# A change to a kernel

A Trainium2 kernel in Tile. Each change is traced through the code before it is run; then its result is given, and at the end why.

## The inputs

From the reference program:

~~~python
D_MODEL = 1024
BATCH = 1
SEQ = 2048
DEPTH = 1
DEC_BATCH = 8
DEC_SEQ = 16
PAST_LEN = 1024
CHUNK = 64
Q_BLOCK = 128
D_MIX = D_MODEL
SB_WIDTH = D_MIX // 2
SB_HEAD_DIM = 64
SB_HEADS = SB_WIDTH // SB_HEAD_DIM
HG_WIDTH = D_MIX - SB_WIDTH
HG_HEAD_DIM = 128
HG_HEADS = HG_WIDTH // HG_HEAD_DIM
SPLIT_WIDTHS = [SB_WIDTH] * 4 + [HG_WIDTH] * 4
D_IN = sum(SPLIT_WIDTHS)
DEEPNORM_ALPHA = (2 * DEPTH) ** 0.25
DEEPNORM_BETA = (8 * DEPTH) ** -0.25
LN_EPS = 1e-5
RMS_EPS = 1e-6
kernel_name = "stickbreak_hgrn2_deepnorm_stream_step"
_first_inputs = setup_inputs
_narrow_inputs = setup_inputs
~~~

The reference program's inputs, by name, type and shape:

~~~text
x_prompt: float32 [1, 2048, 1024]
x_sample: float32 [8, 16, 1024]
cache_k: float32 [1, 8, 8, 1024, 64]
cache_v: float32 [1, 8, 8, 1024, 64]
state_s: float32 [1, 8, 4, 128, 128]
w_in: float32 [1, 1024, 4096]
w_out: float32 [1, 1024, 1024]
lb_logits: float32 [2, 512]
hgrn_norm_g: float32 [1, 512]
ln_g: float32 [1, 1024]
ln_b: float32 [1, 1024]
~~~

## The kernel

This version passes the check below. Parts that the changes do not touch are left out, as marked.

~~~python
from contextlib import ExitStack
import numpy as np
import concourse.bass as bass
import concourse.tile as tile
from concourse import mybir
from concourse._compat import with_exitstack
F32 = mybir.dt.float32
F32R = mybir.dt.float32r
U8 = mybir.dt.uint8
AF = mybir.ActivationFunctionType
ALU = mybir.AluOpType
PSUM = bass.MemoryType.PSUM
DRAM = bass.MemoryType.DRAM
P = 128
DM = 1024
KT = DM // P
T = 2048
NB, TS = 8, 16
PAST = 1024
H, DH = 8, 64
HG, DG = 4, 128
ALPHA = 2.0 ** 0.25
LN_EPS = 1e-5
RMS_EPS = 1e-6
LEVELS = (1, 2, 4, 8, 16, 32, 64)
BLK = 32
C0 = -2
W0 = 6
WL = 3
I0 = 2
PRE = 2
NL = LEVELS.index(BLK)
TW = 384
TX = T + P
CW = 512
PASSES = ((0, 8), (8, 12), (12, 16))
NP = H // 2
HRATE = 1.0
SRATE = 0.9
CRATE = 2
ORATE = 0.9
QA, KA, VA, GA, QH, FH, IH, GH = (512 * i for i in range(8))
def constants():
    i = np.arange(P)
    s, t = i[:, None], i[None, :]
    x = s ^ t
    lev = np.stack([(s < t) & (x >= m) & (x < 2 * m) for m in LEVELS[:NL]] + [s == t], 1)
    f = lambda a: np.ascontiguousarray(a, dtype=np.float32)
    c = {
        "ident": f(s == t),
        "ntri": f(np.where(t < s, 0.0, -2.0 ** 66)),
        "levels": f(lev),
        "tri16": f(np.arange(TS)[None, :] < (i % TS)[:, None]),
        "hmask": f((i // TS)[:, None] == np.arange(H)[None, :]),
    }
    return c
@with_exitstack
def stream_step_kernel(ctx: ExitStack, tc: tile.TileContext, x_prompt, x_sample, cache_k, cache_v, state_s,
# ... lines 59 to 62 left out
    ctx.enter_context(tc.manual_schedule())
    mm, act, dve, pool, dma = nc.tensor.matmul, nc.scalar, nc.vector, nc.gpsimd, nc.sync
    ALLOC = lambda name, bufs=1, **k: tc.tile_pool(name=name, bufs=bufs, **({} if "space" in k and k["space"] == DRAM
                                                                             else {"reuse_waits": "tile"}), **k)
    f32 = lambda ap: ap.bitcast(F32)
    cst = ctx.enter_context(ALLOC("cst"))
    scr = ctx.enter_context(ALLOC("scr", space=DRAM))
    ident = cst.tile([P, P], F32, name="ident")
    dma.dma_start(ident, ident_d)
    identr = cst.tile([P, P], F32R, name="identr")
    ntri = cst.tile([P, P], F32R, name="ntri")
    ones = cst.tile([P, P], F32R, name="ones")
    pool.memset(f32(ones), 1.0)
    lev = cst.tile([P, NL + 1, P], U8, name="lev")
    hmask = cst.tile([P, H], F32, name="hmask")
    qT_d = scr.tile([4, P, TX], F32, name="qT_d")
    kT_d = scr.tile([4, P, TX], F32, name="kT_d")
    gT_d = scr.tile([4, P, TX], F32, name="gT_d")
    zn_d = scr.tile([NB * (TS * H * P + TS)], F32, name="zn_d")
    ks_d = scr.tile([P, 512], F32, name="ks_d")
    vs_d = scr.tile([P, 512], F32, name="vs_d")
    v_d = scr.tile([T, 512], F32, name="v_d")
    mx_d = [scr.tile([P, TX], F32, name=f"mx_d{e}") for e in range(KT)]
    nhalf = cst.tile([P, 4], F32, name="nhalf")
    pool.memset(nhalf, -0.5)
    vecs = cst.tile([P, 12], F32, name="vecs")
    lb = cst.tile([P, HG], F32, name="lb")
    oml = cst.tile([P, HG], F32, name="oml")
    ng = vecs[:, 8:12]
    def copy(eng, dst, src):
        if eng is act:
            act.copy(dst, src)
        elif eng is pool:
            pool.tensor_scalar(dst, src, 1.0, None, ALU.mult)
        else:
            eng.tensor_copy(dst, src)
    def split(eng_hi, eng_lo, hi, lo, src):
        copy(eng_hi, hi, src)
        eng_lo.tensor_tensor(lo, src, f32(hi), ALU.subtract)
    late = []
    def defer(fn, n=2):
        late.append([n, fn])
    def tick():
        for d in late:
            d[0] -= 1
        while late and late[0][0] <= 0:
            late.pop(0)[1]()
    def rsqrt(dst, src, scale, eps):
        pool.tensor_scalar(dst, src, scale, eps, ALU.mult, ALU.add)
        pool.tensor_tensor(dst, dst, nhalf[:, :dst.shape[1]], ALU.pow)
    def bc(ap, n):
        return ap.unsqueeze(2).to_broadcast([ap.shape[0], ap.shape[1], n])
    LZ = 3
    LS = 2
    SB = 2 * LZ + 2
    PB = 4
    GO = 1
    jobs = [(p, b0, b1) for b0, b1 in PASSES for p in range(NP)]
    units = []
    first = {}
    for job, (p, b0, b1) in enumerate(jobs):
        first[job] = len(units)
        for qb in range(b0, b1):
            first.setdefault((p, qb // 4), len(units))
            nk = (qb + 1) * P
            for lo in range((nk - 1) // CW * CW, -1, -CW):
                units.append((job, qb, lo, min(lo + CW, nk), lo + CW >= nk, lo == 0))
    NU = len(units)
    NS = 90
    SH0 = pool
    SH1 = dve
    KE = pool
    WE = dve
    SE = dve
    Ks, Vs, Qs, Gs, Os, U = {}, {}, {}, {}, {}, {}
    todo = {}
    later, later2, later3 = [], [], []
    def at(step, fn):
        todo.setdefault(max(step, -LZ - 9), []).append(fn)
    def load_k(job, i):
        p, b0, b1 = jobs[job]
        c = (b1 - 1) // 8 - i
        if c < 0:
            return
        if i == 0:
            Ks[job] = (stk if job else wn).tile([P, T], F32, name="kst", tag="kst" if job else "wh")
        cs = slice(c * 1024, min((c + 1) * 1024, b1 * P))
        dma.dma_start(Ks[job][:, cs], kT_d[p][:, cs])
    def load_v(job, i):
        p, b0, b1 = jobs[job]
        c = (b1 - 1) // 8 - i
        if c < 0:
            return
        if i == 0:
            Vs[job] = stk.tile([P, 16, P], F32, name="vst", tag="vst")
        v0, v1 = c * 8, min((c + 1) * 8, b1)
        dma.dma_start(Vs[job][:, v0:v1], v_d[v0 * P:v1 * P, p * P:(p + 1) * P].rearrange("(b p) c -> p b c", p=P))
    def load_q(p, g):
        if p == g == 0:
            Qs["pre"] = wn.tile([P, 2, 512], F32, name="qr", tag="wl")
        q = Qs["pre"][:, g] if p == 0 and g < 2 else qk.tile([P, 512], F32, name="qr", tag="qr", bufs=3)
        dma.dma_start(q, qT_d[p][:, g * 512:(g + 1) * 512])
        Qs[(p, g)] = q
    hg_ctx, wn_ctx = ExitStack(), ExitStack()
    wn = wn_ctx.enter_context(ALLOC("wn", side="right"))
    with ExitStack() as ph:
        E = lambda *a, **k: ph.enter_context(ALLOC(*a, **k))
        R = lambda *a, **k: hg_ctx.enter_context(ALLOC(*a, side="right", **k))
# ... lines 171 to 177 left out
        st = [[stp.tile([P, P], F32, name=f"st{h}_{j}") for j in range(3)] for h in range(HG)]
        pp = E("pp", 2, space=PSUM)
        pt = R("pt", 2, space=PSUM)
        psc = R("psc", 2, space=PSUM)
        pho = R("pho", 2, space=PSUM)
        x_s = x_sample.rearrange("b t d -> (b t) d")
        TILES = {0: [(0, 384), (384, 384), (768, 384)], 1: [(0, 384), (384, 384), (768, 256)]}
        def tok0(half, t):
            return T if half == 0 and t >= 1024 else half * 1024 + t
        def spans(half, t0, n):
            if half == 0 and t0 + n > 1024:
                return [(0, t0, 1024 - t0), (1024 - t0, T, t0 + n - 1024)]
            return [(0, half * 1024 + t0, n)]
        A = [(KA, 0), (QA, 0), (VA, 0), (GA, 0), (VA, 2), (KA, 1), (QA, 1), (GA, 1),
             (KA, 2), (QA, 2), (GA, 2), (KA, 3), (QA, 3), (GA, 3)]
        order = []
        for half in range(2):
            a = list(A)
            take = [3, 3, 2, 6]
            for h in range(HG):
                if h % 2 == 0:
                    order.append((half, IH, h))
                order += [(half, sec, h) for sec in (FH, QH, GH)]
                order += [(half, *a.pop(0)) for _ in range(take[h])]
        wide = lambda sec: sec in (VA, IH)
        loads = []
        for i, (half, sec, j) in enumerate(order):
            for c in range(2 if wide(sec) else 1):
                loads.append((i, c))
        raws = {}
        nload = [0]
        def load_raw(upto):
            while nload[0] < len(loads) and nload[0] < upto:
# ... lines 211 to 213 left out
                if wide(sec):
                    r = wp.tile([P, 4, 2 * P], F32, name="wr", tag="wr")
                    dma.dma_start(r, w_in[0][c * 512:(c + 1) * 512, c0:c0 + 2 * P].rearrange("(k p) c -> p k c", p=P))
                else:
                    r = wp.tile([P, KT, P], F32, name="wr", tag="wr")
# ... lines 219 to 225 left out
        def split_w(i):
# ... lines 227 to 230 left out
            hi = (wn if w else wp).tile([P, KT, m * P], F32R, name="wh", tag="wh", bufs=1 if w else 2)
            lo = (wn if w else wp).tile([P, KT, m * P], F32R, name="wl", tag="wl", bufs=1 if w else 2)
            for c in range(m):
                load_raw(first_load[i] + c + 1)
                r = raws.pop((i, c))
                n = 4 // m
                for e in range(2):
                    ks, kr = slice(4 * c + n * e, 4 * c + n * e + n), slice(n * e, n * e + n)
                    split(act, dve if i == 0 and e else pool, hi[:, ks], lo[:, ks], r[:, kr])
            wts[i] = hi, lo
        xT = {}
        xraw = {}
        def load_x(half, b):
            if b >= (9 if half == 0 else 8) or (half, b) in xraw:
                return
            r = xr.tile([P, DM], F32, name=f"x{half}_{b}", tag="x")
            t = tok0(half, b * P)
            dma.dma_start(r, x_s if t == T else x_prompt[0, t:t + P, :])
            xraw[(half, b)] = r
        def prep_x(half, i):
            t0, n = TILES[half][i]
            xh = xt.tile([P, KT, TW], F32R, name="xh", tag=f"xh{i}")
            xl = xt.tile([P, KT, TW], F32R, name="xl", tag=f"xl{i}")
            xT[i] = xh, xl
            for b in range(t0 // P, (t0 + n) // P):
# ... lines 256 to 258 left out
                for k4 in range(2):
                    ps = pt.tile([P, 4, P], F32, name="xT", tag="pt")
# ... lines 261 to 267 left out
        def pe_T(i, o, n, w):
            (wh, wl), (xh, xl) = w, xT[i]
            for k in range(KT):
                mm(o, wh[:, k], xh[:, k, :n], start=k == 0, stop=False)
                mm(o, wh[:, k], xl[:, k, :n], start=False, stop=False)
                mm(o, wl[:, k], xh[:, k, :n], start=False, stop=k == KT - 1)
                if k in (2, 5):
                    yield
        def pe_N(i, o, b, w):
            (wh, wl), (xh, xl) = w, xT[i]
            ts = slice(b * P, (b + 1) * P)
            for k in range(KT):
                mm(o, xh[:, k, ts], wh[:, k], start=k == 0, stop=False)
                mm(o, xh[:, k, ts], wl[:, k], start=False, stop=False)
                mm(o, xl[:, k, ts], wh[:, k], start=False, stop=k == KT - 1)
                if k == 3:
                    yield
        def silu_to(dst, o, n, scalar=None):
            sg = ev.tile([P, TW], F32, name="sg", tag="sg", bufs=1)
            act.activation(sg[:, :n], o, AF.Sigmoid)
            if scalar is None:
                dve.tensor_tensor(dst, o, sg[:, :n], ALU.mult)
            else:
                dve.scalar_tensor_tensor(dst, o, scalar, sg[:, :n], ALU.mult, ALU.mult)
        def evac_T(half, sec, j, i, o, n, hg):
# ... lines 293 to 301 left out
            else:
                e = ev.tile([P, TW], F32, name="ev", tag="ev", bufs=3)
# ... lines 304 to 312 left out
        def k_natural(half, j, t0, n, e):
            nb = n // P
            ps = pt.tile([P, 4, P], F32, name="kn", tag="pt")
            for b in range(nb):
                nc.tensor.transpose(ps[:, b], e[:, b * P:(b + 1) * P], ident)
            kn = ev.tile([P, 3, P], F32, name="kn", tag="kn")
            act.copy(kn[:, :nb], ps[:, :nb])
            defer(lambda: k_store(half, j, t0, n, kn))
        def k_store(half, j, t0, n, kn):
            for a, c, m in spans(half, t0, n):
                b0, bn = a // P, m // P
                if c == T:
                    dma.dma_start(ks_d[:, j * P:(j + 1) * P], kn[:, b0])
                    continue
                for hh in range(2):
                    dma.dma_start(k_prompt[0, 0, 2 * j + hh, c:c + m].rearrange("(b p) d -> p b d", p=P),
                                  kn[:, b0:b0 + bn, hh * DH:(hh + 1) * DH])
        def evac_N(half, sec, j, i, b, o, hg):
            t = TILES[half][i][0] + b * P
            if sec == IH:
                for c in range(2):
                    dve.tensor_copy(hg[c][:, t // P], o[:, c * P:(c + 1) * P])
                return
            vt = ev.tile([P, 256], F32, name="vt", tag="kn")
            act.copy(vt, o)
            defer(lambda: v_store(j, tok0(half, t), vt))
        def v_store(j, r0, vt):
            if r0 == T:
                dma.dma_start(vs_d[:, j * P:j * P + 256], vt)
                return
            dma.dma_start(v_d[r0:r0 + P, j * P:j * P + 256], vt)
            v3 = vt.rearrange("t (h d) -> t h d", d=DH)
            dma.dma_start(v_prompt[0, 0, 2 * j:2 * j + 4, r0:r0 + P].rearrange("h t d -> t h d"), v3)
        def hgrn(half, h, hg, t0, nch):
# ... lines 347 to 353 left out
            if smp:
                s0 = xr.tile([P, NB, P], F32, name="s0", tag="x")
                dma.dma_start(s0, state_s[0, :, h].rearrange("b d e -> d b e"))
            kS = hw.tile([P, TW], F32, name="kS", tag="kS")[:, :n]
            dve.tensor_scalar(kS, f, -1.0, 1.0, ALU.mult, ALU.add)
            sc = hw.tile([P, 3, P], F32, name="sc", tag="sc")
            dp = hw.tile([P, TW], F32, name="dp", tag="kN")[:, :n]
            dh = hw.tile([P, TW], F32R, name="dh", tag="dh")[:, :n]
            dl = hw.tile([P, TW], F32R, name="dl", tag="dl")[:, :n]
# ... lines 363 to 366 left out
            def scores(k):
                ps = psc.tile([P, 4, P], F32, name="ps", tag="ps")
                for c in range(k):
                    mm(ps[:, c], ch(kS, c), ch(q, c), start=True, stop=True)
                return ps[:, :k]
            tot = f
            tot16 = None
            for li, m in enumerate(LEVELS):
# ... lines 375 to 377 left out
                else:
                    ps = psc.tile([P, 4, P], F32, name="ps", tag="ps")
# ... lines 380 to 383 left out
                def keep_scores():
                    if m < BLK:
                        dve.copy_predicated(sc[:, :k], lev[:, li:li + 1].to_broadcast([P, k, P]), ps)
                        return
                    for s0_ in range(0, P, 2 * m):
                        dve.tensor_copy(sc[s0_:s0_ + m, :k, s0_ + m:s0_ + 2 * m], ps[s0_:s0_ + m, :k, :m])
# ... lines 390 to 396 left out
                nt = hw.tile([P, TW // 2 // m], F32, name=f"tot{m}", tag=f"tot{m}")[:, :nn // (2 * m)]
# ... lines 398 to 406 left out
            ps = psc.tile([P, 4, P], F32, name="ps", tag="ps")[:, :nch]
# ... lines 408 to 410 left out
            pk = pt.tile([P, 4, P], F32, name="pk", tag="pt")
            for c in range(nch):
                nc.tensor.transpose(pk[:, c], ch(kS, c), ident)
            kN = hw.tile([P, 3, P], F32, name="kN", tag="kN")
            act.copy(kN[:, :nch], pk[:, :nch])
            if smp:
                qz = xr.tile([P, NB, P], F32, name="qz", tag="x")
# ... lines 418 to 421 left out
            po = pho.tile([P, 4, P], F32, name="po", tag="po")
            pu = pt.tile([P, 4, P], F32, name="pu", tag="pt")
# ... lines 424 to 426 left out
            tmp = hw.tile([P, 2, P], F32, name="stt", tag="stt")
# ... lines 428 to 442 left out
            if smp:
                c = npr
                mm(po[:, c], sc[:, c], iv(c), start=True, stop=False)
                for b in range(NB):
                    mm(po[:, c], qz[:, b], s0[:, b], start=False, stop=b == NB - 1)
            ms = hw.tile([P, 4], F32, name="ms", tag="ms")
            mo = hw.tile([P, 3, P], F32, name="mo", tag="mo")
            for c in range(nch):
                act.activation(mo[:, c], po[:, c], AF.Square, accum_out=ms[:, c:c + 1])
            yield
            rs = hw.tile([P, 4], F32, name="rs", tag="rs")
            rsqrt(rs[:, :nch], ms[:, :nch], 1.0 / DG, RMS_EPS)
            yield
            on = hw.tile([P, 3, P], F32, name="on", tag="on", bufs=1)
            dve.tensor_tensor(on[:, :nch], po[:, :nch], bc(rs[:, :nch], P), ALU.mult)
            yield
            pq = pt.tile([P, 4, P], F32, name="pq", tag="pt")
            for c in range(nch):
                nc.tensor.transpose(pq[:, c], on[:, c], ident)
            dve.tensor_tensor(mo[:, :nch], pq[:, :nch], g.rearrange("p (c t) -> p c t", t=P), ALU.mult)
            mf = mo.rearrange("p c t -> p (c t)")
            for a, c, m in spans(half, t0, n):
                defer(lambda a=a, c=c, m=m: dma.dma_start(mx_d[4 + h][:, c:c + m], mf[:, a:a + m]), 2)
            if half == 1 and t0 + n == 1024:
                dma.dma_start(s_prompt[0, 0, h], st[h][(c0 // 3 + 3 * half + 1) % 3])
            if smp:
# ... lines 469 to 472 left out
                for b in range(NB):
                    if b % 4 == 0:
                        pb = psc.tile([P, 4, P], F32, name="pb", tag="ps")
                        mm(pb, kN[:, npr], iz[:, b:b + 4], start=True, stop=True)
                    o = npr * P // TS + b
                    dve.scalar_tensor_tensor(s0[:, b], s0[:, b], tot16[:, o:o + 1], pb[:, b % 4], ALU.mult, ALU.add)
                defer(lambda: dma.dma_start(s_sample[0, :, h].rearrange("b d e -> d b e"), s0), 2)
        def small():
            levf = xr.tile([P, NB, P], F32, name="levf", tag="x")[:, :NL + 1]
            dma.dma_start(levf, levels_d)
            dma.dma_start(hmask, hmask_d)
            vraw = xr.tile([12, P], F32, name="vraw", tag="x")
            dma.dma_start(vraw[0:8, :], lb_logits.rearrange("r (h p) -> (r h) p", p=P))
            dma.dma_start(vraw[8:12, :], hgrn_norm_g[0].rearrange("(h p) -> h p", p=P))
            nt_raw = xr.tile([P, P], F32, name="nt_raw", tag="x")
# ... lines 488 to 492 left out
            pv = pt.tile([P, 512], F32, name="pv", tag="pt")
            nc.tensor.transpose(pv[:, :12], vraw, ident[:12, :12])
            dve.tensor_copy(vecs, pv[:, :12])
            mx = cst.tile([P, HG], F32, name="lbmx")
            ee = cst.tile([P, 2, HG], F32, name="lbe")
            den = cst.tile([P, HG], F32, name="lbd")
# ... lines 499 to 506 left out
        chains = []
        credit = [0.0]
        def step_chain():
            if not chains:
                return False
            g = chains.pop(0)
            done = next(g[1], 0) == 0
            if not done:
                chains.insert(min(1, len(chains)), g)
            return True
        RATE = HRATE
        prep = []
        def run_prep(n):
            while prep and n:
                if next(prep[0], 0) == 0:
                    prep.pop(0)
                else:
                    n -= 1
        def weave(rate):
            tick()
            run_prep(1)
            credit[0] = min(credit[0] + rate, 2.0)
            while credit[0] >= 1.0 and step_chain():
                credit[0] -= 1.0
        def drain(upto):
            while any(c[0] <= upto for c in chains):
                step_chain()
                tick()
        def gen1(g):
            for _ in g:
                yield 1
# ... lines 538 to 548 left out
        for i, (half, sec, j) in enumerate(order):
            hg = None
            if sec == IH:
                drain(4 * half + j - 2)
                for c in range(2):
                    ihs[j + c] = hp.tile([P, 9, P], F32, name="hi", tag="hi", bufs=3)
                hg = [ihs[j], ihs[j + 1]]
            elif sec in (FH, QH, GH):
                if sec == FH:
                    drain(4 * half + j - 2)
                    hgs[j] = {a: hp.tile([P, 3 * TW], F32, name=f"h{a}", tag=f"h{a}") for a in "qfg"}
                    hgs[j]["i"] = ihs[j]
                hg = hgs[j]
            w = wts.pop(i)
            last = i + 1 < len(order) and order[i + 1][0] != half
            if i == len(order) - 1:
                load_k(0, 0)
# ... lines 566 to 571 left out
            for ti, (t0, n) in enumerate(TILES[half]):
                if wide(sec):
                    for b in range(n // P):
                        ps = pp.tile([P, 512], F32, name="pj", tag="pj")
# ... lines 576 to 580 left out
                else:
                    ps = pp.tile([P, 512], F32, name="pj", tag="pj")
                    o = ps[:, :n]
                    for _ in pe_T(ti, o, n, w):
                        weave(RATE)
                    if i == 1 and ti == 0:
                        next(consts, None)
                    for a in pend:
                        k_natural(*a)
                    pend = []
                    kn = evac_T(half, sec, j, ti, o, n, hg)
                    if kn:
                        pend.append(kn)
                    weave(RATE)
                if ti == (i == 0):
                    split_w(i + 1)
                elif ti == 1 and i + 2 < len(order):
                    load_raw(first_load[i + 2] + 2)
                if last:
                    prep.append(gen1(prep_x(1, ti)))
            if i == 0:
                next(consts)
            if sec == GH:
                for t0, n in TILES[half]:
                    chains.append((4 * half + j, gen1(hgrn(half, j, hg, t0, n // P))))
        for a in pend:
            k_natural(*a)
        for _ in range(4):
            tick()
    with ExitStack() as ph:
        E = lambda *a, **k: ph.enter_context(ALLOC(*a, **k))
        stk = E("stk", 2)
        qk = E("qk", 2)
        row = E("row", 2)
        fix = E("fix")
        wtp = E("wtp", 4)
        pz = E("pz", 2, space=PSUM)
        one = []
        smp_ctx = ExitStack()
        skr = smp_ctx.enter_context(ALLOC("skr"))
        tri16 = fix.tile([P, TS], F32, name="tri16")
        dma.dma_start(tri16, tri16_d)
        NK = 4
        keeps = [fix.tile([P, CW + 1], F32, name=f"keep{i}") for i in range(NK)]
        for t in keeps:
            pool.memset(t[:, CW:CW + 1], 1.0)
        SC = DH ** -0.5
        cnt = [0]
        def new_keep(ks):
            cnt[0] += 1
            return ks[cnt[0] % len(ks)]
        def scan(kp, wd, carry, pr):
            kr = kp[:, CW - wd:CW + 1][:, ::-1]
            by = one[0].to_broadcast([P, wd + 1]) if one else kr
            dve.tensor_tensor_scan(pr[:, CW - wd:CW + 1][:, ::-1], kr, by, carry, ALU.mult, ALU.bypass)
        def load_g(p, g):
            gt = qk.tile([P, 512], F32, name="gt", tag="gt", bufs=3)
            dma.dma_start(gt, gT_d[p][:, g * 512:(g + 1) * 512])
            Gs[(p, g)] = gt
        for job, (p, b0, b1) in enumerate(jobs):
            n0 = first[job] - LZ
            for i in range(2):
                if job:
                    at(n0 - 5 + 2 * i, lambda j=job, i=i: load_k(j, i))
                at(n0 + i if job else -99, lambda j=job, i=i: load_v(j, i))
            for g in range(b0 // 4, b1 // 4):
                n1 = first[(p, g)] - LZ
                if job:
                    at(n1 - 4, lambda p=p, g=g: load_q(p, g))
                at(n1 + GO if job else -99, lambda p=p, g=g: load_g(p, g))
        def z_part(u):
            if u >= NU or u < 0:
                return
            job, qb, lo, hi, top, bot = units[u]
            wd = hi - lo
            q, k = Qs[(jobs[job][0], qb // 4)], Ks[job]
            q0 = qb % 4 * P
            zs = [pz.tile([P, CW], F32, name="z", tag="pz") for _ in range(2)]
            if top:
                for z in zs:
                    mm(z[:, wd - P:wd], identr, ntri, start=True, stop=False, skip_group_check=True)
            for a, z in enumerate(zs):
                r = slice(a * DH, (a + 1) * DH)
                mm(z[:, :wd], q[r, q0:q0 + P], k[r, lo:hi], start=not top, stop=True, skip_group_check=True)
            for a, z in enumerate(zs):
                s = row.tile([P, CW], F32, name="s", tag="s", bufs=SB)
                act.activation(s[:, :wd], z[:, :wd], AF.Sigmoid, scale=SC)
                kp = new_keep(keeps)
                if a == 0 or u >= NS:
                    act.activation(kp[:, CW - wd:CW], z[:, :wd], AF.Sigmoid, scale=-SC)
                else:
                    later.append(lambda kp=kp, s=s: KE.tensor_scalar(kp[:, CW - wd:CW], s[:, :wd], -1.0, 1.0,
                                                                     ALU.mult, ALU.add))
                U[(u, a)] = [s, kp]
        def s_part(u, a):
            if u >= NU or u < 0:
                return
            job, qb, lo, hi, top, bot = units[u]
            wd = hi - lo
            s, kp = U[(u, a)]
            pr = row.tile([P, CW + 1], F32, name="pr", tag="pr", bufs=PB)
            scan(kp, wd, 1.0 if top else U[(u - 1, a)][1], pr)
            pool.tensor_tensor(s[:, :wd], s[:, :wd], pr[:, CW - wd + 1:CW + 1], ALU.mult)
            U[(u, a)] = [s, pr[:, CW - wd:CW - wd + 1]]
        WT = {}
        def t_part(u, a):
            if u < 0:
                return
            job, qb, lo, hi, top, bot = units[u]
            nw = hi - lo
            pt_ = pw.tile([P, 512], F32, name="wt", tag="pw")
            th = wtp.tile([P, 512], F32, name="wh", tag="wh")
            for x in range(0, nw, P):
                nc.tensor.transpose(pt_[:, x:x + P], U[(u, a)][0][:, x:x + P], ident)
            copy(act, th[:, :nw], pt_[:, :nw])
            WT[(u, a)] = th
        def c_part(u):
            if u < 0 or u >= NU:
                return
            job, qb, lo, hi, top, bot = units[u]
            p = jobs[job][0]
            if top:
                Os[p] = pa.tile([P, 512], F32, name="po", tag="po")
            o, v, n = Os[p], Vs[job], (hi - lo) // P
            th = [WT.pop((u, a)) for a in range(2)]
            for x in range(n):
                for a in range(2):
                    r = slice(a * DH, (a + 1) * DH)
                    mm(o[r, :P], v[:, lo // P + x, r], th[a][:, x * P:(x + 1) * P],
                       start=top and x == 0, stop=bot and x == n - 1)
            if bot:
                finish(p, qb)
        mos = {}
        def finish(p, qb):
            po, gt, e = Os.pop(p), Gs[(p, qb // 4)], qb % 2
            if e == 0:
                mos[p] = qk.tile([P, 2, P], F32, name="mo", tag="mo", bufs=3)
            mo = mos[p]
            later.append(lambda: dve.tensor_tensor(mo[:, e], po[:, :P], gt[:, qb % 4 * P:(qb % 4 + 1) * P], ALU.mult))
            def store():
                dma.dma_start(mx_d[p][:, (qb - 1) * P:(qb + 1) * P], mo)
                done.add((p, qb // 2))
            if e:
                defer(store, 4)
        def sample_init():
            dma.dma_start(qs, qT_d[:, :, T:].rearrange("a p t -> p a t"))
            dma.dma_start(ks, kT_d[:, :, T:].rearrange("a p t -> p a t"))
            yield
            load_ks(0, 1)
            dma.dma_start(vs, vs_d)
            dma.dma_start(gs, gT_d[:, :, T:].rearrange("a p t -> p a t"))
            for t in qbd:
                pool.memset(t, 0.0)
            for _ in range(I0):
                yield
            for g in range(2):
                zn = px.tile([P, 4, P], F32, name="zn", tag="px")
                for i in range(4):
                    a = slice(g * DH, g * DH + DH)
                    mm(zn[:, i], qs[a, i], ks[a, i], start=True, stop=True)
                s = sk.tile([P, CW], F32, name="ss", tag="ss", bufs=2)
                act.activation(s.rearrange("p (h t) -> p h t", t=P), zn, AF.Sigmoid, scale=SC)
# ... lines 743 to 745 left out
            for h in range(H):
                o = (h % 2 * 4 + h // 2) * P
                dma.dma_start(snc[h * TS:(h + 1) * TS], zv[:, :, o:o + TS].rearrange("b t s -> t b s"))
            later.append(lambda: pool.tensor_tensor(snc, snc, tri16.unsqueeze(1).to_broadcast([P, NB, TS]), ALU.mult))
        kraws, vraws = {}, {}
        def load_ks(b, c):
            if b >= NB:
                return
            t = skr.tile([P, 4, H, DH], F32, name="kr", tag="kr", bufs=2)
            dma.dma_start(t, cache_k[0, b, :, c * CW:(c + 1) * CW].rearrange("h (p j) d -> p j h d", j=4))
            kraws[(b, c)] = t
        def load_vs(b, c, jh):
            t = sk.tile([P, H, 2, DH], F32, name="vr", tag="vr", bufs=4)
            dma.dma_start(t, cache_v[0, b, :, c * CW:(c + 1) * CW].rearrange(
                "h (p j) d -> p h j d", j=4)[:, :, 2 * jh:2 * jh + 2])
            vraws[(b, c, jh)] = t
        rows = {}
        def sample_k(b, c):
            qb = qbd[b % 2]
            cs = slice(b * TS, (b + 1) * TS)
            if c == 1:
                for a, eng in ((0, act), (1, dve)):
                    copy(eng, qb[a * DH:(a + 1) * DH, :, a * TS:(a + 1) * TS], qs[a * DH:(a + 1) * DH, :, cs])
                sn = sk.tile([P, P], F32, name="sn", tag="sn")
                pool.memset(sn, 0.0)
                pool.tensor_copy(sn[:, cs], snc[:, b])
                rows[b] = sn
            load_ks(*((b, 0) if c == 1 else (b + 1, 1)))
            kr = kraws.pop((b, c))
            ks_ = []
            for p in range(4):
                pk = px.tile([P, 4, P], F32, name="pk", tag="px")
                for j in range(4):
                    nc.tensor.transpose(pk[:, j], kr[:, j, 2 * p:2 * p + 2].rearrange("p h d -> p (h d)"), ident)
                kt = sk.tile([P, 4, P], F32, name="kt", tag="kt", bufs=4)
                act.copy(kt, pk)
                ks_.append(kt)
                yield
            yield
            zs = px.tile([P, 4, P], F32, name="zs", tag="px")
            for p in range(4):
                mm(zs[32 * p:32 * p + 32], qb[:, p], ks_[p], start=True, stop=True)
            yield
            s = sk.tile([P, CW], F32, name="ss", tag="ss", bufs=2)
# ... lines 790 to 794 left out
        def row_keep(s, wd, name):
            kp = skeeps[name]
            SE.tensor_scalar(kp[:, CW - wd:CW], s, -1.0, 1.0, ALU.mult, ALU.add)
            return kp
        def row_scan(kp, wd, carry):
            pr = sk.tile([P, CW + 1], F32, name="spr", tag="spr", bufs=2)
            scan(kp, wd, carry, pr)
            return pr
        def w_t(w, nj, tag, bufs):
            pt_ = px.tile([P, 4, P], F32, name="swt", tag="px")
            for j in range(nj):
                nc.tensor.transpose(pt_[:, j], w[:, j], ident)
            wt_ = sk.tile([P, nj, P], F32, name=tag, tag=tag, bufs=bufs)
            copy(act, wt_, pt_[:, :nj])
            return wt_
        so = {}
        def sample_r(b, c):
            s = rows.pop((b, c))
            kp = row_keep(s, CW, 0)
            if c == 1:
                sn = rows.pop(b)
                kn = row_keep(sn, P, 1)
            yield
            yield
            if c == 1:
                pn = row_scan(kn, P, 1.0)
                rows["carry"] = pn[:, CW - P:CW - P + 1]
                wn = sk.tile([P, 1, P], F32, name="swn", tag="swn")
# ... lines 823 to 828 left out
            w = sk.tile([P, 4, P], F32, name="sw", tag="sw", bufs=2)
# ... lines 830 to 833 left out
        def sample_v(b, c):
            w = rows.pop("w")
            if c == 1:
                rows["tn"] = w_t(rows.pop("n"), 1, "swN", 1)
            yield
            rows[("t", c)] = w_t(w, 4, "swT", 3)
            yield
            yield
            if c == 1:
                return
            tn, t1, t0 = rows.pop("tn"), rows.pop(("t", 1)), rows.pop(("t", 0))
            blocks = [(tn[:, 0], lambda p: vs[:, p * P:(p + 1) * P])]
            for cc, t in ((1, t1), (0, t0)):
                for j in range(4):
                    v = vraws.pop((b, cc, j // 2)) if j % 2 else vraws[(b, cc, j // 2)]
                    blocks.append((t[:, j], lambda p, v=v, j=j: v[:, 2 * p:2 * p + 2, j % 2]))
            o = so[b] = px.tile([P, P], F32, name="so", tag="px")
            for n, (t, v) in enumerate(blocks):
                for p in range(4):
                    r = slice(32 * p, 32 * p + 32)
                    mm(o[r], t[:, r], v(p), start=n == 0, stop=n == len(blocks) - 1)
                if n in (2, 4, 6):
                    if b + 1 < NB:
# ... lines 857 to 861 left out
        def sample_o(b):
            om = sk.tile([P, P], F32, name="om", tag="om")
            act.copy(om, so.pop(b))
            yield
            yield
            pse = px.tile([P, 4, 2, TS], F32, name="pse", tag="px")
            nc.tensor.transpose(pse.rearrange("q p a t -> q (p a t)"), om, ident)
            def gate():
                for a in range(2):
                    r = slice(a * DH, (a + 1) * DH)
                    dve.tensor_tensor(ms_[r, :, b * TS:(b + 1) * TS], pse[r, :, a],
                                      gs[r, :, b * TS:(b + 1) * TS], ALU.mult)
            later.append(gate)
            yield
        def all_samples():
# ... lines 877 to 882 left out
            for n in range(len(seq) + 3):
                live = []
                if n >= 3 and seq[n - 3][1] == 0:
                    live.append(sample_o(seq[n - 3][0]))
                for lag, stage in ((2, sample_v), (1, sample_r), (0, sample_k)):
                    if 0 <= n - lag < len(seq):
                        live.append(stage(*seq[n - lag]))
                while live:
                    live = [g for g in live if next(g, 0) is None]
                    yield
            for p in range(4):
                dma.dma_start(mx_d[p][:, T:], ms_[:, p])
        done = set()
        credit = [0.0]
        def run_later():
            now = later[:]
            later[:], later2[:], later3[:] = later2[:], later3[:], []
            for fn in now:
                fn()
        def run_steps(n0, n1, guest, rate):
            for n in range(n0, n1):
                for fn in todo.pop(n, []):
                    fn()
                for i in range(2):
                    run_later()
                    s_part(n + LS, i)
                    if 0 <= n < NU:
                        t_part(n, i)
                    if i == 1:
                        z_part(n + LZ)
                        c_part(n - 1)
                    tick()
                    if n >= -LZ:
                        credit[0] += rate
                    while credit[0] >= 1:
                        next(guest, None)
                        credit[0] -= 1
        def last_chains():
            while step_chain():
                yield
        run_steps(-LZ - 9, 0, last_chains(), CRATE)
        while step_chain():
            tick()
        for _ in range(4):
            tick()
        hg_ctx.close()
        pw = E("pw", 2, space=PSUM)
        px = E("px", 2, space=PSUM)
        pa = E("pa", 1, space=PSUM)
        one.append(E("pone", 1, space=PSUM).tile([P, 1], F32, name="one"))
        dve.memset(one[0], 1.0)
        sk = smp_ctx.enter_context(ALLOC("sk"))
        gs = sk.tile([P, 4, P], F32, name="gs")
        ks = sk.tile([P, 4, P], F32, name="ks")
        vs = sk.tile([P, 512], F32, name="vs")
        snc = sk.tile([P, NB, TS], F32, name="snc")
        ms_ = sk.tile([P, 4, P], F32, name="ms_")
        skeeps = [sk.tile([P, CW + 1], F32, name="skp0"), sk.tile([P, CW + 1], F32, name="skp1")]
        for t in skeeps:
            pool.memset(t[:, CW:], 1.0)
        qs = sk.tile([P, 4, P], F32, name="qs")
        qbd = [sk.tile([P, 4, 32], F32, name=f"qbd{i}") for i in range(2)]
        at(first[1], wn_ctx.close)
        def new_rows(h):
            for src, dst in ((ks_d, k_sample), (vs_d, v_sample)):
                dma.dma_start(dst[0, :, h], src[:, h * DH:(h + 1) * DH].rearrange("(b t) d -> b t d", t=TS))
        for h in range(H):
            at(NS + 4 * h, lambda h=h: new_rows(h))
        guest = all_samples()
        credit[0] = C0
        run_steps(0, NS, guest, SRATE)
        for _ in guest:
            run_later()
        smp_ctx.close()
# ... lines 957 to 960 left out
        woh = wo.tile([P, KT, DM], F32R, name="woh")
        wol = wo.tile([P, KT, DM], F32R, name="wol")
        lng = wo.tile([P, DM], F32, name="lng")
        lnb = wo.tile([P, DM], F32, name="lnb")
        xs_f = x_sample.rearrange("b t d -> (b t) d")
        ysf = y_sample.rearrange("b t d -> (b t) d")
        L = {}
        BLKS = [16] + list(range(16))
        def ready(k):
            return BLKS[k] == 16 or all((p, BLKS[k] // 2) in done for p in range(NP))
        def out_load(k):
            if k >= len(BLKS) or k in L or not ready(k):
                return
            blk = BLKS[k]
            ms = []
            for hf in range(2):
                m = pools[0].tile([P, 4, P], F32, name="mt", tag=f"mt{hf}")
                for e in range(4):
                    dma.dma_start(m[:, e], mx_d[4 * hf + e][:, blk * P:(blk + 1) * P])
                ms.append(m)
            L[k] = {"m": ms}
        def out_x(k):
            if k not in L or "x" in L[k]:
                return
            blk = BLKS[k]
            x = pools[1].tile([P, DM], F32, name="xr", tag="xr", bufs=3)
            dma.dma_start(x, xs_f if blk == 16 else x_prompt[0, blk * P:(blk + 1) * P, :])
            L[k]["x"] = x
        def out_split(k, hf):
            if k not in L or hf in L[k]:
                return
            mh = pools[0].tile([P, 4, P], F32R, name="mh", tag=f"mh{hf}")
            ml = pools[0].tile([P, 4, P], F32R, name="ml", tag=f"ml{hf}")
            split(act, pool, mh, ml, L[k]["m"][hf])
            L[k][hf] = mh, ml
        def out_mm(k, ps, e, cs):
            mh, ml = (t[:, e % 4] for t in L[k][e // 4])
            mm(ps, mh, woh[:, e, cs], start=e == 0, stop=False)
            mm(ps, mh, wol[:, e, cs], start=False, stop=False)
            mm(ps, ml, woh[:, e, cs], start=False, stop=e == KT - 1)
        def add(k, bs, c, cs, ps):
            x = L[k]["x"]
            if k == len(BLKS) - 1:
                add_x(x, bs, c, cs, ps)
            else:
                later.append(lambda: add_x(x, bs, c, cs, ps))
        def out_first():
            raw = {}
            def load(e):
                if e < KT:
                    raw[e] = io.tile([P, DM], F32, name="wor", tag="xr", bufs=3)
                    dma.dma_start(raw[e], w_out[0, e * P:(e + 1) * P, :])
# ... lines 1013 to 1017 left out
            bs = io.tile([P, 2, 6], F32, name="bs", tag="bs")
            ps = [px.tile([P, 512], F32, name="py", tag="px") for _ in range(2)]
            for i in range(2 * KT + WL):
                e, c = divmod(i, 2)
                if e < KT:
# ... lines 1023 to 1027 left out
                    copy(act, h, r)
                    later.append(lambda eng=eng, h=h, l=l, r=r: eng.tensor_tensor(l, r, f32(h), ALU.subtract))
                if i in (0, 2):
                    out_split(0, i // 2)
# ... lines 1032 to 1044 left out
        def out_proj():
            yield from out_first()
            for k, blk in list(enumerate(BLKS))[1:]:
                while k not in L:
                    out_load(k)
                    yield
                    yield
                for hf in range(2):
                    if hf not in L[k]:
                        out_split(k, hf)
                        yield
                out_load(k + 1)
                while tails:
                    run_tail()
                    yield
                out_x(k)
                x = L[k]["x"]
                bs = io.tile([P, 2, 6], F32, name="bs", tag="bs")
                for c in range(2):
                    cs = slice(c * 512, (c + 1) * 512)
                    ps = px.tile([P, 512], F32, name="py", tag="px")
                    for e in range(KT):
                        out_mm(k, ps, e, cs)
                        if e % 2 == 1:
                            if c == 1 and e % 4 == 3:
                                out_split(k + 1, e // 4)
                            run_tail()
                            out_load(k + 1)
                            out_x(k + 1)
                            yield
                    add(k, bs, c, cs, ps)
                tails.extend(norm(blk, x, bs))
            while tails:
                run_tail()
                yield
        tails = []
        def run_tail():
            if tails:
                tails.pop(0)()
        def add_x(x, bs, c, cs, ps):
            dve.scalar_tensor_tensor(x[:, cs], x[:, cs], ALPHA, ps, ALU.mult, ALU.add)
            dve.bn_stats(bs[:, c], x[:, cs])
        def norm(blk, x, bs):
            mv = io.tile([P, 2], F32, name="mv", tag="mv")
            rd = io.tile([P, 1], F32, name="rd", tag="rd")
            def stats():
                dve.bn_aggr(mv, bs)
                rsqrt(rd, mv[:, 1:2], 1.0, LN_EPS)
            def center(cs, eng):
                if eng is dve:
                    dve.scalar_tensor_tensor(x[:, cs], x[:, cs], mv[:, 0:1], lng[:, cs], ALU.subtract, ALU.mult)
                else:
                    dve.tensor_scalar(x[:, cs], x[:, cs], mv[:, 0:1], rd, ALU.subtract, ALU.mult)
                    pool.tensor_tensor(x[:, cs], x[:, cs], lng[:, cs], ALU.mult)
            def shift(cs, eng):
                if eng is dve:
                    dve.scalar_tensor_tensor(x[:, cs], x[:, cs], rd, lnb[:, cs], ALU.mult, ALU.add)
                else:
                    pool.tensor_tensor(x[:, cs], x[:, cs], lnb[:, cs], ALU.add)
            def store(cs):
                dma.dma_start(ysf[:, cs] if blk == 16 else y_prompt[0, blk * P:(blk + 1) * P, cs], x[:, cs])
            h0, h1 = slice(0, 512), slice(512, DM)
            if blk == BLKS[-1]:
                return [stats] + [f for h in (h0, h1) for f in (lambda h=h: center(h, dve), lambda h=h: shift(h, dve),
                                                                lambda h=h: store(h))]
            def both():
                shift(h0, SH0)
                shift(h1, SH1)
            skip = lambda: None
            return [skip, stats, skip, skip, lambda: center(h0, SH0), lambda: center(h1, SH1), both,
                    lambda: store(slice(0, DM))]
        guest = out_proj()
        run_steps(NS, NU + 1, guest, ORATE)
        run_later()
        run_later()
        run_later()
        for _ in range(4):
            tick()
        for _ in guest:
            run_later()
_INS = ["x_prompt", "x_sample", "cache_k", "cache_v", "state_s", "w_in", "w_out", "lb_logits", "hgrn_norm_g",
        "ln_g", "ln_b"]
_OUTS = [(1, T, DM), (NB, TS, DM), (1, 1, H, T, DH), (1, 1, H, T, DH), (1, 1, HG, DG, DG),
         (1, NB, H, TS, DH), (1, NB, H, TS, DH), (1, NB, HG, DG, DG)]
def kernel(**inputs):
    import concourse.bacc as bacc
    from concourse.bass_utils import run_bass_kernel_spmd
    nc = bacc.Bacc("TRN2", target_bir_lowering=False, num_devices=1)
    arrays, args = {}, []
    for name, a in [(n, np.ascontiguousarray(inputs[n])) for n in _INS] + list(constants().items()):
        arrays[f"in_{name}"] = a
        args.append(nc.dram_tensor(f"in_{name}", a.shape, mybir.dt.from_np(a.dtype), kind="ExternalInput").ap())
    for i, shape in enumerate(_OUTS):
        args.append(nc.dram_tensor(f"out_{i}", shape, F32, kind="ExternalOutput").ap())
# ... lines 1139 to 1143 left out
~~~

## The check

Each version is built for the chip and then run in the instruction-level simulator with its race detector on. The run must end, and the outputs must be finite and agree with the reference within bounds. A version can fail by a data race, a semaphore race, a deadlock, NaN or inf, wrong values, a read of memory that it has not written, or a refusal by the build. The simulator fills memory that was never written with NaN and refuses most reads of bytes that still belong to an earlier tile. Tile gives a tile its slot at its first write; tiles of one tag take their slots in the order in which the code first writes them, while other ready work may be reordered; a deadlock over slots is found when the kernel is built.

## Change 1, to the kernel above

~~~diff
--- before.py
+++ after.py
@@ -129,6 +129,7 @@
                 units.append((job, qb, lo, min(lo + CW, nk), lo + CW >= nk, lo == 0))
     NU = len(units)
     NS = 90
+    CB = 2
     SH0 = pool
     SH1 = dve
     KE = pool
@@ -613,7 +614,7 @@
         qk = E("qk", 2)
         row = E("row", 2)
         fix = E("fix")
-        wtp = E("wtp", 4)
+        wtp = E("wtp", 8)
         pz = E("pz", 2, space=PSUM)
         one = []
         smp_ctx = ExitStack()
@@ -700,23 +701,26 @@
             job, qb, lo, hi, top, bot = units[u]
             p = jobs[job][0]
             if top:
-                Os[p] = pa.tile([P, 512], F32, name="po", tag="po")
-            o, v, n = Os[p], Vs[job], (hi - lo) // P
-            th = [WT.pop((u, a)) for a in range(2)]
+                slot[0] += 1
+            o, v, n = po[:, slot[0] % 4], Vs[job], (hi - lo) // P
+            th = [WT.pop((u, a), None) for a in range(2)]
+            if th[0] is None:
+                return
             for x in range(n):
                 for a in range(2):
                     r = slice(a * DH, (a + 1) * DH)
-                    mm(o[r, :P], v[:, lo // P + x, r], th[a][:, x * P:(x + 1) * P],
-                       start=top and x == 0, stop=bot and x == n - 1)
+                    mm(o[r], v[:, lo // P + x, r], th[a][:, x * P:(x + 1) * P],
+                       start=top and x == 0, stop=bot and x == n - 1, skip_group_check=True)
             if bot:
-                finish(p, qb)
+                finish(p, qb, o)
         mos = {}
-        def finish(p, qb):
-            po, gt, e = Os.pop(p), Gs[(p, qb // 4)], qb % 2
+        slot = [0]
+        def finish(p, qb, o):
+            gt, e = Gs[(p, qb // 4)], qb % 2
             if e == 0:
                 mos[p] = qk.tile([P, 2, P], F32, name="mo", tag="mo", bufs=3)
             mo = mos[p]
-            later.append(lambda: dve.tensor_tensor(mo[:, e], po[:, :P], gt[:, qb % 4 * P:(qb % 4 + 1) * P], ALU.mult))
+            later.append(lambda: dve.tensor_tensor(mo[:, e], o, gt[:, qb % 4 * P:(qb % 4 + 1) * P], ALU.mult))
             def store():
                 dma.dma_start(mx_d[p][:, (qb - 1) * P:(qb + 1) * P], mo)
                 done.add((p, qb // 2))
@@ -910,7 +914,9 @@
                         t_part(n, i)
                     if i == 1:
                         z_part(n + LZ)
-                        c_part(n - 1)
+                        if n % CB == 0 or n >= NU:
+                            for c in range(n - CB, n):
+                                c_part(c)
                     tick()
                     if n >= -LZ:
                         credit[0] += rate
@@ -928,7 +934,7 @@
         hg_ctx.close()
         pw = E("pw", 2, space=PSUM)
         px = E("px", 2, space=PSUM)
-        pa = E("pa", 1, space=PSUM)
+        po = E("pa", 1, space=PSUM).tile([P, 4, P], F32, name="po")
         one.append(E("pone", 1, space=PSUM).tile([P, 1], F32, name="one"))
         dve.memset(one[0], 1.0)
         sk = smp_ctx.enter_context(ALLOC("sk"))
@@ -1065,9 +1071,10 @@
                     ps = px.tile([P, 512], F32, name="py", tag="px")
                     for e in range(KT):
                         out_mm(k, ps, e, cs)
-                        if e % 2 == 1:
-                            if c == 1 and e % 4 == 3:
+                        if e % 4 == 3:
+                            if c == 1:
                                 out_split(k + 1, e // 4)
+                            run_tail()
                             run_tail()
                             out_load(k + 1)
                             out_x(k + 1)
@@ -1111,10 +1118,10 @@
                 shift(h0, SH0)
                 shift(h1, SH1)
             skip = lambda: None
-            return [skip, stats, skip, skip, lambda: center(h0, SH0), lambda: center(h1, SH1), both,
+            return [skip, skip, stats, skip, lambda: center(h0, SH0), lambda: center(h1, SH1), both,
                     lambda: store(slice(0, DM))]
         guest = out_proj()
-        run_steps(NS, NU + 1, guest, ORATE)
+        run_steps(NS, NU + 1, guest, ORATE / 2)
         run_later()
         run_later()
         run_later()
~~~

### Trace

1. The hunks in order.
 - `CB = 2`: a Python constant.
 - `wtp` goes from 4 to 8 buffers of tag "wh", 2 KiB each per partition.
 - `c_part`: `Os[p]` with tag "po" goes away. A quarter of one persistent tile, `po[:, slot[0] % 4]`, replaces it. A missing `WT` entry returns early, and `skip_group_check=True` is added.
 - `finish` takes `o`, and the gate reads `o`.
 - `run_steps`: `c_part` runs for two units on even n, or when `n >= NU`.
 - `po` is one [128,4,128] fp32 PSUM tile of 2 KiB.
 - `out_proj`: one yield per four `e` in place of two, with two `run_tail()` calls.
 - `norm`: the skips move around `stats`.
 - The guest rate is `ORATE / 2`.

2. Does every unit reach `c_part` exactly once? Units per p are 4·(1+2+3+4) = 40, so NU = 160.
 - n = -12…0 gives only negative c, which return before `po` is touched; `po` is assigned before `run_steps(0, NS, …)`.
 - n = 2 gives 0 and 1. n = 88 gives 86 and 87. n = 90, in the call `run_steps(NS, NU + 1, …)`, gives 88 and 89.
 - n = 160 gives 158 and 159.
 - The `n >= NU` clause coincides with an even n, so no unit repeats and `slot` is never bumped twice.
 Each `WT` entry exists by then, because `t_part(c)` ran at step c < n. The early return is never taken for a valid unit.

3. Names. `c_part` does not assign `po`, so it is the enclosing variable. The `po` in `hgrn` is local to that generator. `finish(p, qb, o)` gives the lambda a per-call `o`, and `mo`, `e`, `gt` are per-call too. `slot` is bound before any call. This closes.

4. Can "wh" deadlock? At even n, units n-2, n-1 and n are live before the batch: six tiles. The batch ends the use of n-2 and n-1, leaving two; step n+1 brings four. The ninth tile written after unit n-2's first belongs to unit n+2, and its predecessor's last reader was issued at step n. Four buffers would not have sufficed; eight do.

5. Accumulation bits in the shared bank. The Trainium skill's PSUM page says a `first_mm` matmul clears the bits, not the data, for the whole bank on the quadrants written. Can a `start` interrupt an open group?
 - Units run job by job, qb by qb, lo descending. A group runs from its `top` unit to its `bot` unit, and the next `top` is the following unit.
 - For units 0 and 1 (qb 0 and 1, one 512-wide chunk each): slot 1 starts and finishes, then slot 2 starts. Slot 1 keeps its data.
 - For a long group (qb 15: lo 1536, 1024, 512, 0) only the first matmul of each half has `start`. The a = 0 half covers quadrants 0 and 1, the a = 1 half quadrants 2 and 3, so neither clears the other.
 Two groups are never open in the same quadrant. The sums are right.

6. Bank conflict: the DVE gate reads one quarter while TensorE may fill another quarter of the same bank. All four quarters belong to one tile, and Tile orders two engines on one bank within a tensor. The gate is issued at step n+1, i = 0, after the batch at n; the next batch is issued at n+2 and must wait for that read. Contraction covers all 128 partitions for both halves, so the column tiles differ but no row tiles do. This closes as well.

7. Could a quarter be overwritten before its gate? A batch opens at most two slots, and `run_later` issues the gates of the groups that end in a batch before the next batch. The count of four exceeds that. The gate has one PSUM input, `o`, and one SBUF input, `gt`, which is legal for VectorE.

8. Later readers of shared slots.
 - `vst` has 2 buffers: job j is loaded at first[j]-3, and job j-2's last `c_part` comes at or before first[j-1]+1. Jobs are 12, 12 and 16 units long, so at least 8 steps remain.
 - "gt" has 3 buffers: group k is loaded at first[k]-2 and reuses group k-3, which ended about first[k-2]+2. Two successive groups span at least 12 units.
 - "mo" has 3 buffers: with qb 0 and 1 in one batch, `finish` makes the tile, queues both gates, then `defer(store, 4)`. The ticks leave 3, 2, 1, 0, and the store comes at step n+2, after the gates at n+1.

9. The end: at n = 160 `finish(3, 15)` queues its gate and a store with one tick spent. The three `run_later()` calls issue the gate and the four `tick()` calls the store. `done` is complete before the final `for _ in guest`, so `while k not in L` cannot spin for ever.

10. `out_proj`. `out_split(k + 1, e // 4)` still runs at c = 1 with e = 3 and e = 7, after the matmuls that read that half. The question is whether `stats` can be traced before the postponed `add_x`.
 - Tails are drained at the head of the next block, one per yield: skip, skip, stats.
 - Each next() has a `run_later` before it, since credit stays below 1 and grows by 0.45.
 - In the final loop `run_later` follows each next().
 So `add_x` for c = 1 precedes `stats`. The paired `run_tail()` finds an empty list in the loop.

11. "py" in `px`, 2 buffers: c = 0's add is issued at the yield after e = 3 of c = 1, before the next block's c = 0 allocates. c = 1's add is issued during the next block's tail yields. "xr" has 3 buffers: at most x of k and of k+1 are live, and block k's store is a tail run before block k+1's matmuls. The slower rate only gives `out_first` more `run_later` calls between its pieces; `out_first` is partly left out.

12. Space. PSUM: pz 2, pw 2, px 2, pa 1, pone 1, which is 8 banks as before. SBUF grows by 8 KiB. In the output phase: constants about 3.2, stk 32, qk 15, row 24, fix 8, wtp 16, wo 72, xr 12, about 182 KiB. The `pools[0]` tiles are 12 KiB per buffer, giving about 194 or, with two buffers, about 206.5, against roughly 208. The buffer counts at lines 957 to 960 and in the recurrent-phase pools at 171 to 177 are left out, so the total cannot be formed. It stays a risk without evidence of overflow.

13. Weighing. The riskiest new access is the gate's read of one quarter of the `po` bank around another quarter's accumulation. Being one tile, with gates issued before the next batch by `run_later()`, closes it. The batch counts, slots and tails agree. The remaining doubt is SBUF space in unseen pools, which would show as a build refusal. The forecast is a pass.

Verdict before the run: it passes the check (chance of passing: 80 in 100).

### Result

The version passed the check.

## Why change 1 passed

A near version read memory that it had not written, or went out of bounds:

~~~text
RuntimeError: Attempt to read data for sbuf tensor bs_17958 (id: 2247) accessed memory that's potentially conflicting with
  - bs_17145 (line 1068, id: 2120)
~~~

From that version to this one:

~~~diff
--- before.py
+++ after.py
@@ -921,5 +921,5 @@
                     if n >= -LZ:
                         credit[0] += rate
-                    while credit[0] >= 1 and (i or n < NS):
+                    while credit[0] >= 1:
                         next(guest, None)
                         credit[0] -= 1
@@ -1072,7 +1072,8 @@
                     for e in range(KT):
                         out_mm(k, ps, e, cs)
-                        if e % 2 == 1:
-                            if c == 1 and e % 4 == 3:
+                        if e % 4 == 3:
+                            if c == 1:
                                 out_split(k + 1, e // 4)
+                            run_tail()
                             run_tail()
                             out_load(k + 1)
@@ -1118,8 +1119,8 @@
                 shift(h1, SH1)
             skip = lambda: None
-            return [skip, stats, skip, skip, lambda: center(h0, SH0), lambda: center(h1, SH1), both,
+            return [skip, skip, stats, skip, lambda: center(h0, SH0), lambda: center(h1, SH1), both,
                     lambda: store(slice(0, DM))]
         guest = out_proj()
-        run_steps(NS, NU + 1, guest, ORATE)
+        run_steps(NS, NU + 1, guest, ORATE / 2)
         run_later()
         run_later()
~~~

The easiest place to break is the handover from `later.append(lambda: add_x(x, bs, c, cs, ps))` to `dve.bn_aggr(mv, bs)`. An `add_x` queued this way is traced only when `run_later()` runs, while `stats` is traced from the guest. The rule is in the code: a `run_later()` must fall between them.

In the near version `(i or n < NS)` let the guest run only at i = 1 after NS. Credit of 2 × 0.9 = 1.8 per step then allowed two `next(guest, None)` calls with no `run_later()` between. The first call could queue the c = 1 add and run `skip`. The second could run `stats`, because the list began `[skip, stats, …]`. `bn_aggr` then read `bs[:, 1]` before it was written. The message names a read of `bs_17958` meeting bytes of `bs_17145`; the only reader of `bs` in the printed code is that `bn_aggr`.

Here `credit[0] += rate` adds 0.45 to less than 1 and `while credit[0] >= 1:` spends it in every half step, so one call at most follows each `run_later()`, and `[skip, skip, stats, …]` puts `stats` two calls after the queueing. Either change alone would seem to separate the pair (not run).

The shared accumulation bank holds too: groups open one after another in each quadrant, and a new `start` clears bits, not data (PSUM page).

The trace in hindsight. The forecast was right. Step 10 decided it: it asked whether `stats` could precede the postponed `add_x`, and closed this with one guest call per `run_later()` and two skips, exactly what the near version lacked. One detail is false: step 5 gives units 0 and 1 "one 512-wide chunk each", while `min(lo + CW, nk)` makes them 128 and 256 wide; each is still a single chunk, so its conclusion stands. Recounted: 160 units, two per batch; the fifth "wh" tile would have blocked with four buffers; the `mo` store falls at step n+2. Step 12 rested on left-out lines 171 to 177 and 957 to 960, step 11 partly on `out_first`; the pass settles the build's space and the simulated order of those parts. It settles nothing about the chip.

To carry over. When a change alters how often a generator is stepped between flushes of a deferred-work list, count the generator steps from queueing a write to tracing its reader, and check that a flush falls between them.
